# A change to a kernel

A Trainium2 kernel in Tile. Each change is traced through the code before it is run; then its result is given, and at the end why.

## The inputs

From the reference program:

~~~python
D_MODEL = 1024
BATCH = 1
SEQ = 512
DEPTH = 1
D_POOL = D_MODEL // 2
POOL_WINDOWS = (2, 4, 8, 16)
N_POOL_GROUPS = len(POOL_WINDOWS)
POOL_GROUP_DIM = D_POOL // N_POOL_GROUPS
V_HEAD_DIM = 64
N_HEADS = (D_MODEL // 2) // V_HEAD_DIM
D_ATTN = N_HEADS * V_HEAD_DIM
D_MIX = D_POOL + D_ATTN
QK_NOPE_DIM = 64
QK_ROPE_DIM = 32
QK_DIM = QK_NOPE_DIM + QK_ROPE_DIM
Q_LORA_RANK = D_MODEL // 4
KV_LORA_RANK = D_MODEL // 8
ROPE_THETA = 10000.0
Q_BLOCK = 128
D_IN_PROJ = D_POOL + Q_LORA_RANK + KV_LORA_RANK + QK_ROPE_DIM
N_EXPERTS = 32
TOP_K = 4
D_EXPERT = D_MODEL
SWIGLU_ALPHA = 1.702
SWIGLU_LIMIT = 7.0
MOE_BLOCK = 128
RMS_EPS = 1e-6
kernel_name = 'hymba_pool_mla_moe_block'
_drawn_inputs = setup_inputs
def setup_inputs(seed: int = 0) -> dict:
    key = jax.random.key(seed)
    ks = jax.random.split(key, 24)
    L, D, E, F = DEPTH, D_MODEL, N_EXPERTS, D_EXPERT
    nrm = lambda k, shape, fan_in: jax.random.normal(k, shape, jnp.float32) * (fan_in ** -0.5)
    gain = lambda k, shape: 1.0 + 0.05 * jax.random.normal(k, shape, jnp.float32)
    small = lambda k, shape: 0.01 * jax.random.normal(k, shape, jnp.float32)
    x = jax.random.normal(ks[0], (BATCH, SEQ, D), jnp.float32)
    positions = jnp.broadcast_to(jnp.arange(SEQ, dtype=jnp.int32), (BATCH, SEQ))
    return {
        'x': x,
        'positions': positions,
        'g_attn_norm': gain(ks[1], (L, D)),
        'w_in': nrm(ks[2], (L, D, D_IN_PROJ), D),
        'w_pool': nrm(ks[3], (L, N_POOL_GROUPS, POOL_GROUP_DIM, POOL_GROUP_DIM), POOL_GROUP_DIM),
        'b_pool': small(ks[4], (L, N_POOL_GROUPS, POOL_GROUP_DIM)),
        'pool_scale': gain(ks[5], (L, D_POOL)),
        'g_q_a': gain(ks[6], (L, Q_LORA_RANK)),
        'w_q_b': nrm(ks[7], (L, Q_LORA_RANK, N_HEADS * QK_DIM), Q_LORA_RANK),
        'g_kv_a': gain(ks[8], (L, KV_LORA_RANK)),
        'w_kv_b': nrm(ks[9], (L, KV_LORA_RANK, N_HEADS * (QK_NOPE_DIM + V_HEAD_DIM)), KV_LORA_RANK),
        'g_out_pool': gain(ks[10], (L, D_POOL)),
        'g_out_attn': gain(ks[11], (L, D_ATTN)),
        'w_out': nrm(ks[12], (L, D_MIX, D), D_MIX),
        'g_ffn_norm': gain(ks[13], (L, D)),
        'w_router': nrm(ks[14], (L, D, E), D),
        'b_router': small(ks[15], (L, E)),
        'w_gate_up': nrm(ks[16], (L, E, D, 2 * F), D),
        'b_gate_up': small(ks[17], (L, E, 2 * F)),
        'w_down': nrm(ks[18], (L, E, F, D), F),
        'b_down': small(ks[19], (L, E, D)),
        'g_final': gain(ks[20], (D,)),
    }
def setup_inputs(seed=0):
    import zlib
    import numpy as np
    out = dict(_drawn_inputs(seed))
    spreads = {}
    factors = {'b_gate_up': 8.0, 'b_down': 8.0}
    for name, (base, spread) in spreads.items():
        noise = np.random.default_rng([zlib.crc32(name.encode()), seed]).standard_normal(out[name].shape)
        drawn = base * np.exp(spread * noise) if base else spread * noise
        out[name] = __import__('jax').numpy.asarray(drawn.astype(out[name].dtype))
    for name, factor in factors.items():
        out[name] = (out[name] * factor).astype(out[name].dtype)
    return out
~~~

## The kernel

This version passes the check below. Parts that the changes do not touch are left out, as marked.

~~~python
import itertools
from contextlib import ExitStack
import numpy as np
import concourse.bass as bass
import concourse.tile as tile
from concourse import mybir
from concourse._compat import with_exitstack
from concourse.masks import make_identity
F32 = mybir.dt.float32
F32R = mybir.dt.float32r
BF16 = mybir.dt.bfloat16
F16 = mybir.dt.float16
# ... lines 13 to 17 left out
PSUM = bass.MemoryType.PSUM
NOSYNC = mybir.DependencyInfo(mybir.DependencyClass.NoSync, mybir.DependencyReason.DATA)
DRAM = bass.MemoryType.DRAM
P = 128
T = 512
NT = 4
D = 1024
KD = 8
H = 8
E = 32
EPS = 1e-6
WINDOWS = (2, 4, 8, 16)
NRING = 2
# ... lines 31 to 44 stand in the diff
XKV = ("SVSV", "SSSS")
NRAW = 4
NPR = 7
LAGN = 5
C_ATTN, C_FFN, C_QA, C_KVA, C_BPOOL, C_PSC, C_OPOOL, C_OATTN, C_INV, C_SGN, C_E, C_KEY = 0, 8, 16, 18, 19, 23, 27, 31, 35, 36, 37, 38
# ... lines 50 to 59 left out
    for _ in range(3):
# ... lines 61 to 74 left out
    for _ in range(3):
# ... lines 76 to 83 left out
        self.tc, self.engine, self.on = tc, engine, False
# ... lines 85 to 93 left out
def block_kernel(ctx: ExitStack, tc: tile.TileContext, xT, x, pos, vecs, w_in, w_pool, w_qb, w_kvb, w_out,
                 w_router, b_router, w_gate_up, b_gate_up, w_down, b_down, g_final, ranks, out, dbg=None):
    nc = tc.nc
    V, S, G, PE = nc.vector, nc.scalar, nc.gpsimd, InOrder(tc, nc.tensor)
    dma = nc.sync.dma_start
    cst = ctx.enter_context(tc.tile_pool(name="cst", bufs=1))
    ring = ctx.enter_context(tc.tile_pool(name="ring", bufs=NRING))
    qk = ctx.enter_context(tc.tile_pool(name="qk", bufs=4))
    hbp = ctx.enter_context(tc.tile_pool(name="hbp", bufs=2))
# ... lines 103 to 112 left out
    def col(c):
        return cols[:, c:c + 1]
# ... lines 115 to 118 left out
    pools = {"ps": phase_p.enter_context(tc.tile_pool(name="ps", bufs=1, space=PSUM))}
    wv = phase_a.enter_context(tc.tile_pool(name="wv", bufs=1))
    wa = phase_a.enter_context(tc.tile_pool(name="wa", bufs=1))
    wk = phase_a.enter_context(tc.tile_pool(name="wk", bufs=1))
    def scr(name, dt=F32, n=T):
        return wk.tile([P, n], dt, tag="scr", bufs=NSCR, name=name)
    def pt(name, tag="ps", bufs=7):
        return pools["ps"].tile([P, T], F32, tag=tag, bufs=bufs, name=name)
    negmask = wk.tile([P, P], BF16, name="negmask")
    G.memset(negmask, 0.0)
    G.affine_select(out=negmask, in_=negmask, compare_op=ALU.is_ge, fill=-1e30, base=0,
                    pattern=[[-1, P]], channel_multiplier=1)
    onesb = cst.tile([P, P], BF16, name="onesb")
    G.memset(onesb, 1.0)
    triu = cst.tile([P, P], BF16, name="triu")
    G.memset(triu, 1.0)
    G.affine_select(out=triu, in_=triu, compare_op=ALU.is_gt, fill=0.0, base=0, pattern=[[1, P]],
                    channel_multiplier=-1)
    iota_s = cst.tile([P, P], F32, name="iota_s")
    G.iota(iota_s, pattern=[[1, P]], base=1, channel_multiplier=0, allow_small_or_imprecise_dtypes=True)
    iota_p1 = cst.tile([P, 1], F32, name="iota_p1")
# ... lines 140 to 148 stand in the diff
        dma(wraw[key], src)
    def split_w(key, scale=None):
        raw = wraw.pop(key)
        hi = wk.tile([P, T], F32R, tag="whi", bufs=4, name="whi")
        lo = wk.tile([P, T], F32R, tag="wlo", bufs=4, name="wlo")
        if scale is None:
            S.copy(hi, raw)
            (G if key[:2] == ("out", 0) else V).tensor_tensor(lo, raw, hi.bitcast(F32), op=ALU.subtract)
# ... lines 157 to 164 left out
    for k in range(KD):
        xt_raw.append(wk.tile([P, T], F32, tag="pr", bufs=NPR, name="xtraw"))
# ... lines 167 to 173 left out
    for hf in range(2):
        for k in range(2):
            load_w(("q", hf, k), w_qb[k * P:(k + 1) * P, hf * T:(hf + 1) * T])
    load_w(("kv", 1), w_kvb[:, T:2 * T])
    load_w(("pool",), w_pool)
    for z in range(2):
        for c in range(2):
            for k in range(4):
                row = (z * 4 + k) * P
# ... lines 183 to 188 stand in the diff
    tabq = wa.tile([P, T], F32, name="tabq")
    tabk = wa.tile([P, T], F32, name="tabk")
    ang = scr("ang")
    rnd = scr("rnd")
    V.tensor_copy(ang, posi)
    V.tensor_scalar(ang, ang, col(C_INV), None, op0=ALU.mult)
    MAGIC = 12582912.0
    V.tensor_scalar(rnd, ang, float(1.0 / (2 * np.pi)), MAGIC, op0=ALU.mult, op1=ALU.add)
    V.tensor_scalar(rnd, rnd, MAGIC, None, op0=ALU.subtract)
# ... lines 198 to 204 left out
    V.tensor_scalar(ang, ang, col(C_SGN), None, op0=ALU.mult)
# ... lines 206 to 212 left out
    hTs = {p: [qk.tile([P, 4, T], F32R, tag="slot", name=f"hT{p}") for _ in range(2)] for p in "hl"}
# ... lines 214 to 218 left out
    def col_sums(c0, sq, first=True, last=True):
# ... lines 220 to 279 left out
        G.tensor_tensor(sqs[1], sqs[1], sqs[2], op=ALU.add)
# ... lines 281 to 309 left out
    for g, w in enumerate(WINDOWS):
        cur, step, lo_ = us[g], 1, 1
# ... lines 312 to 321 left out
    kTs, qTs = ([qk.tile([P, 4, T], F32, tag="slot", name=name) for _ in range(2)] for name in ("kT", "qT"))
# ... lines 323 to 333 left out
    for hf in range(2):
# ... lines 335 to 366 left out
    def flip(h, qt):
# ... lines 368 to 370 left out
        pr, _ = probs.pop((h, qt))
# ... lines 372 to 404 left out
    def mixer(g, dh, dl):
        pm = pt("pm")
        gs = slice(g * P, (g + 1) * P)
# ... lines 408 to 430 left out
    def out_proj(z, c, tt):
        cs = slice(c * T, (c + 1) * T)
# ... lines 433 to 445 left out
    parts = {}
# ... lines 447 to 459 left out
    def bias_parts(c):
        cs = slice(c * T, (c + 1) * T)
# ... lines 462 to 468 left out
        G.tensor_tensor(braw, braw, bt, op=ALU.subtract)
# ... lines 470 to 474 left out
    for n, u in enumerate(units + [None] * LAG):
# ... lines 476 to 485 left out
        if n >= 2:
            next(fill, None)
    for _ in fill:
        pass
    grms[1] = group_rms(1)
    ss2 = cst.tile([P, NT, 2], F32, name="ss2")
    ms2 = cst.tile([P, NT], F32, name="ms2")
# ... lines 493 to 500 stand in the diff
        if t == NT - 1 and c:
            junk = cst.tile([P, T], BF16, name="junk3")
# ... lines 503 to 505 left out
        ts, k = slice(t, t + 1), 1.0 / (D * SCALE * SCALE)
# ... lines 507 to 511 left out
    def row_parts(t):
        for c in range(2):
            cs = slice(c * T, (c + 1) * T)
# ... lines 515 to 528 left out
    def last_logits(c, t):
# ... lines 530 to 533 left out
        yield
    def choose(a, b, src):
        for t in range(a, b):
            V.scalar_tensor_tensor(logits[:, t, :], src[:, (t - a) * E:(t - a + 1) * E], r2s[:, t:t + 1], br,
# ... lines 538 to 544 stand in the diff
            PE.transpose(tp[:, k * P:(k + 1) * P], y[:, t, (4 * c + k) * P:(4 * c + k + 1) * P], ident)
            yield
        if t == NT - 1 and c:
            xk = cst.tile([P, T], F32, tag="xk3", name="xk3")
# ... lines 549 to 551 left out
        (V.tensor_copy if XKV[c][t] == "V" else S.copy)(xk, tp)
    def places(out_, m, tt=range(NT)):
# ... lines 554 to 559 left out
    oh0 = cst.tile([P, NT, P], F16, name="oh0")
    rows0 = {}
    def first_slots(tt):
# ... lines 563 to 571 stand in the diff
                d = 4 * b + i
                ops = [(t, q) for t in tt for q in range(2)]
                for n, (t, q) in enumerate(ops):
                    PE.matmul(rows0[b][:, i * P:(i + 1) * P], lhsT=hb[q][:, t, d * P:(d + 1) * P], rhs=oh0[:, t, :],
                              start=(tt[0] == 0 and i + n == 0),
                              stop=(tt[-1] == NT - 1 and i == 3 and n == len(ops) - 1))
                yield
# ... lines 579 to 589 left out
        for _ in g:
# ... lines 591 to 594 left out
    pools["ps"] = phase_p.enter_context(tc.tile_pool(name="ps2", bufs=1, space=PSUM, reuse_waits="tile"))
    for b in range(2):
        rows0[b] = pt("rows0", "rows", 2)
# ... lines 598 to 604 left out
        for _ in out_proj(1, 1, [t]):
# ... lines 606 to 626 left out
    phase_a.close()
    sp = ctx.enter_context(tc.tile_pool(name="sp", bufs=4, reuse_waits="tile"))
# ... lines 629 to 634 stand in the diff
    pair = []
    def slot():
        i = nslot[0] % nring
        nslot[0] += 1
        if i == nring - 1:
            if not pair:
                pair.append(hbp.tile([P, 2, D], F32, tag="hb", name="xr"))
            return hbp.tile([P, 2 * D], F32, tag="hb", name="slot")
        return (ring if i < NRING else qk if i < NRING + 4 else ringb).tile([P, 2 * D], F32, tag="slot", name="slot")
    wslots = {}
    lastload = []
    def load_slot(dst, src):
        r = dma(dst, src)
        if lastload:
            tc.add_manual_dep(r.ins, lastload[-1].name, NOSYNC, reason="order of the loads")
        lastload[:] = [r.ins]
    def load_gate_up(r, w, ks=range(KD)):
        for k in ks:
            wslots[r, "gu", k] = slot()
            load_slot(wslots[r, "gu", k], w[k * P:(k + 1) * P, :])
    def load_down(r, w, js=range(KD // 2)):
        for j in js:
            v = slot()
            load_slot(v.rearrange("p (a d) -> p a d", a=2), w[2 * j * P:2 * (j + 1) * P, :].rearrange("(a p) d -> p a d", p=P))
            wslots[r, "dn", j] = v
# ... lines 660 to 665 left out
    wdown = {}
    def load_expert(r, e):
# ... lines 668 to 681 stand in the diff
        for t in range(NT):
            if big(r):
                V.tensor_scalar(oh[:, t, :], iota_s, src[:, t:t + 1], None, op0=ALU.is_equal)
            else:
                V.tensor_scalar(oh[:, t, :].rearrange("p (a b) -> p a b", a=2),
                                iota_s[:, 0:64].unsqueeze(1).to_broadcast([P, 2, 64]), src[:, t:t + 1], None,
# ... lines 688 to 695 stand in the diff
        if big(r):
            V.tensor_scalar(idx, slots[r][:, 5:6], 0.0, None, op0=ALU.max)
        else:
            q = mate(r)
            V.tensor_scalar(idx[0:64], slots[r][0:64, 5:6], 0.0, None, op0=ALU.max)
            V.tensor_scalar(idx[64:P], slots[r if q is None else q][64:P, 5:6], 0.0, None, op0=ALU.max)
        rows[r] = pair[0][:, nfetch[0] % 2, :]
        nfetch[0] += 1
        G.indirect_dma_start(out=rows[r], out_offset=None, in_=hrow,
                             in_offset=bass.IndirectOffsetOnAxis(ap=idx[:, 0:1], axis=0), bounds_check=T - 1,
                             oob_is_err=False)
    def gather(r):
        if big(r):
            hi = mo.tile([P, KD, P], F32R, tag="xgh", bufs=1, name="xgh")
            lo = mo.tile([P, KD, P], F32R, tag="xgl", bufs=1, name="xgl")
            xg[r] = hi, lo
            def split_rows(d, v):
                g = gs[:, d:d + 1]
                S.activation(hi[:, d, :], v, AF.Copy, scale=g)
                V.scalar_tensor_tensor(lo[:, d, :], v, g, hi[:, d, :].bitcast(F32), op0=ALU.mult, op1=ALU.subtract)
        else:
            xs = mo.tile([P, KD, P], F32, tag="xgs", bufs=2, name="xgs")
            xg[r] = xs[:, :, 0:64]
# ... lines 719 to 726 stand in the diff
            pb = bank("m")
            for i in range(4):
                d = 4 * b + i
                PE.transpose(pb[:, i * P:(i + 1) * P], xr[:, d * P:(d + 1) * P], ident)
            v = pb.rearrange("p (a b) -> p a b", b=P)
            if big(r):
                for i in range(4):
                    split_rows(4 * b + i, v[:, i, :])
            else:
                V.tensor_tensor(xs[:, 4 * b:4 * b + 4, :], v, gs[:, 4 * b:4 * b + 4].unsqueeze(2).to_broadcast([P, 4, P]),
                                op=ALU.mult)
            yield
    def slot_info(r, ax=None):
        ax = aux[:, :, r, :] if ax is None else ax
        oh = onehot.pop(r)
        sp = bank("m")
        for t in range(NT):
            PE.matmul(sp[:, 0:4], lhsT=oh[:, t, :], rhs=ax[:, t, :], start=(t == 0), stop=(t == NT - 1))
        sl = mo.tile([P, 7], F32, tag="sl", bufs=8, name="sl")
        V.tensor_copy(sl[:, 0:4], sp[:, 0:4])
        V.tensor_scalar(sl[:, 5:6], sl[:, 0:1], sl[:, 1:2], -1.0, op0=ALU.add, op1=ALU.add)
        V.tensor_scalar(sl[:, 6:7], sl[:, 2:3], sl[:, 3:4], 1.0 / SCALE, op0=ALU.add, op1=ALU.mult)
        slots[r] = sl
# ... lines 750 to 755 left out
    presplit, banks = {}, {}
    nsplit = [0]
    def split_item(r, what, k):
        w = wslots.pop((r, what, k))
        out_ = []
        for hf in range(2):
# ... lines 762 to 779 stand in the diff
            todo = [(hf, c) for hf in range(2) for c in range(2)] if k < KD - 1 else [
                (hf, c) for c in range(2) for hf in range(2)]
            parts = presplit.pop((r, "gu", k))
            for n, (hf, c) in enumerate(todo):
                cs = slice(c * T, (c + 1) * T)
# ... lines 785 to 803 stand in the diff
        u = mo.tile([P, T], F32, tag="au", bufs=2, name="au")
        if gbias is not None:
# ... lines 806 to 808 left out
        V.tensor_scalar(g, gb, 7.0, None, op0=ALU.min)
        S.activation(sg, g, AF.Sigmoid, scale=1.702)
        V.tensor_scalar(u, ub, 7.0, -7.0, op0=ALU.min, op1=ALU.max)
        V.scalar_tensor_tensor(u, u, 1.0, g, op0=ALU.add, op1=ALU.mult)
        V.tensor_tensor(u, u, sg, op=ALU.mult)
# ... lines 814 to 817 left out
    def turn(r, us_):
        if big(r):
            hi = mo.tile([P, KD, P], F32R, tag="ath", bufs=1, name="ath")
            lo = mo.tile([P, KD, P], F32R, tag="atl", bufs=1, name="atl")
            actT[r] = hi, lo
        else:
            at = mo.tile([P, 2, 4, 64], F32, tag="ath" if onx(r) else "ats", bufs=1, name="ats")
            actT[r] = at.rearrange("p a b s -> p (a b) s")
        for c, u in enumerate(us_):
            if c:
                yield
            tp = bank("m")
            for j in range(4):
                PE.transpose(tp[:, j * P:(j + 1) * P], u[:, j * P:(j + 1) * P], ident)
            if big(r):
                v = tp.rearrange("p (a b) -> p a b", b=P)
                S.copy(hi[:, 4 * c:4 * c + 4, :], v)
                V.tensor_tensor(lo[:, 4 * c:4 * c + 4, :], v, hi[:, 4 * c:4 * c + 4, :].bitcast(F32),
# ... lines 836 to 841 stand in the diff
        last = j == KD // 2 - 1
        if big(r):
            hi, lo = actT[r]
            parts = presplit.pop((r, "dn", j))
            for a, (wh, wl) in enumerate(parts):
                k = 2 * j + a
                for n, (s_, m_) in enumerate(((hi, wh), (hi, wl), (lo, wh))):
                    for c in range(2):
                        PE.matmul(banks[r][c], lhsT=s_[:, k, :], rhs=m_[:, c * T:(c + 1) * T],
                                  start=(k == 0 and n == 0), stop=(k == KD - 1 and n == 2))
# ... lines 852 to 856 left out
            yh = mo.tile([P, 2, T], F32R, tag="ybh", bufs=1, name="ybh")
            yl = mo.tile([P, 2, T], F32R, tag="ybl", bufs=1, name="ybl")
# ... lines 859 to 866 left out
        else:
            at, db = actT[r], banks[r][0]
            par = KINDS[:r].count("S") % 2
            w = wslots.pop((r, "dn", j)).rearrange("p (a d) -> p a d", a=2)
            for k in range(2 * j, 2 * j + 2):
                for q in range(2):
                    c = q ^ par
                    PE.matmul(db[64 * q:64 * q + 64, :], lhsT=at[:, k, :], rhs=w[:, k - 2 * j, c * T:(c + 1) * T],
                              start=(k == 0), stop=(k == KD - 1))
# ... lines 876 to 887 stand in the diff
                S.activation(yh[ps_, c], db[ps_, :], AF.Copy, scale=slots[r][ps_, 6:7])
            for ps_, c in places:
                V.scalar_tensor_tensor(yl[ps_, c], db[ps_, :], slots[r][ps_, 6:7], yh[ps_, c].bitcast(F32),
                                       op0=ALU.mult, op1=ALU.subtract)
    def down_last(r, gf):
        at = actT.pop(r)
        yh = mo.tile([P, 2, T], F32R, tag="ybh", bufs=1, name="ybh")
        yl = mo.tile([P, 2, T], F32R, tag="ybl", bufs=1, name="ybl")
        sc = mo.tile([P, T], F32R, tag="sc", bufs=1, name="sc")
        V.tensor_scalar(sc, iota_t, slots[r][:, 5:6], None, op0=ALU.is_equal)
        after = final_norm(gf)
        for c in range(2):
            cs = slice(c * T, (c + 1) * T)
# ... lines 901 to 917 left out
    def combine(keys, with_bias=False, after=None):
        parts = [(c, sc, [v[:, c] for v in yb[key]]) for key in keys for c, sc in enumerate(scat.pop(key))]
        return combine_parts(parts, with_bias, after)
    def combine_parts(parts, with_bias, after):
        for t, c in sorted([(t, c) for t in range(NT) for c in range(2)], key=lambda v: v[after is not None]):
            ts = slice(t * P, (t + 1) * P)
            cs = slice(c * T, (c + 1) * T)
# ... lines 925 to 933 left out
    def spread(gf):
        for c in range(2):
            cs = slice(c * T, (c + 1) * T)
# ... lines 937 to 939 left out
    def final_norm(gf):
# ... lines 941 to 944 left out
        def half(t, c):
            cs = slice(c * T, (c + 1) * T)
# ... lines 947 to 956 left out
            if b == t + 1:
# ... lines 958 to 961 left out
                for q in range(a, b):
                    V.scalar_tensor_tensor(o[q][:, cs], y[:, q, cs], rf[:, q:q + 1], gf[:, cs], op0=ALU.mult,
                                           op1=ALU.mult)
                    S.activation(o[q][:, 0:T], o[q][:, 0:T], AF.Copy, scale=rf[:, q:q + 1])
                    dma(out[q * P:(q + 1) * P, :], o[q])
        return half
# ... lines 968 to 974 stand in the diff
    pools["pm"] = ctx.enter_context(tc.tile_pool(name="pm", bufs=1, space=PSUM, reuse_waits="tile"))
    ix = rp.tile([P, NT, 8], U32, name="ix8")
    for t in range(NT):
        V.max_index(ix[:, t, :], mx[:, t, :], logits[:, t, :])
    ixf = rp.tile([P, NT, 4], F32, name="ixf")
# ... lines 980 to 987 left out
    pw = bank("m")
# ... lines 989 to 992 left out
    maskb = mo.tile([P, NT, 4, E], BF16, tag="ss1", bufs=1, name="maskb")
    V.tensor_copy(maskb, mask.unsqueeze(2).to_broadcast([P, NT, 4, E]))
    cn = bank("m")
# ... lines 996 to 1002 left out
    V.tensor_tensor(ex, mx[:, :, 0:4], mx[:, :, 0:1].to_broadcast([P, NT, 4]), op=ALU.subtract)
    S.activation(ex, ex, AF.Exp)
    den = rp.tile([P, NT], F32, name="den")
    V.tensor_reduce(den, ex, axis=AX.X, op=ALU.add)
    V.reciprocal(den, den)
    V.tensor_tensor(ex, ex, den.unsqueeze(2).to_broadcast([P, NT, 4]), op=ALU.mult)
    V.tensor_tensor(eq, eq, ex.rearrange("p t j -> p (t j)").unsqueeze(2).to_broadcast([P, NT * 4, E]), op=ALU.mult)
# ... lines 1010 to 1017 stand in the diff
            S.copy(bd[:, cs], bdraw[c])
            G.tensor_tensor(bd[32:64, cs], bdraw[c][32:64, :], bd[32:64, cs].bitcast(F32), op=ALU.subtract)
# ... lines 1020 to 1026 stand in the diff
    ove = dr.tile([1, E], I32, name="ove")
    def ordering():
# ... lines 1029 to 1035 stand in the diff
        V.tensor_reduce(rank, gt, axis=AX.X, op=ALU.add)
        m4 = rp.tile([P, E], F32, name="m4")
        V.tensor_scalar(m4, posrank, rank, None, op0=ALU.is_equal)
        mblk = rp.tile([2 * E, 2 * E], F32, name="mblk")
        G.memset(mblk, 0.0)
        V.tensor_copy(mblk[0:E, 0:E], m4[0:E, :])
        V.tensor_copy(mblk[E:2 * E, E:2 * E], m4[E:2 * E, :])
        V.tensor_copy(m4b, m4)
        g3 = mo.tile([P, NT, 3, E], F32R, tag="ss0", bufs=1, name="g3")
        for i in range(2):
            V.tensor_copy(g3[:, :, i, :], pg[:, :, 1, :])
        V.tensor_tensor(g3[:, :, 2, :], pg[:, :, 1, :], g3[:, :, 0, :].bitcast(F32), op=ALU.subtract)
        yield
# ... lines 1049 to 1061 stand in the diff
        pgv = pgo[:, 0:NT * 2 * E].rearrange("p (t a e) -> p t a e", t=NT, a=2)
        V.tensor_copy(posm, pgv[:, :, 0, :])
        ga = rp.tile([P, NT, E], F32, name="ga")
        V.tensor_scalar(ga, pgv[:, :, 1, :], SCALE, None, op0=ALU.mult)
        yield
        for c in range(2):
            S.dma_start(bdraw[c], b_down[:, c * T:(c + 1) * T].unsqueeze(0).to_broadcast([3, E, T]))
# ... lines 1069 to 1073 left out
        yield
        gp = bank("m")
        for t in range(NT):
            PE.transpose(gp[0:96, t * P:(t + 1) * P], g3[:, t].rearrange("p a e -> p (a e)").bitcast(F32), ident)
        S.copy(gT, gp[0:96, :])
# ... lines 1079 to 1086 stand in the diff
        nb4 = rp.tile([P, 4], F32, name="nb4")
        V.tensor_scalar(nb4, iota_t[:, 0:T].rearrange("p (a b) -> p a b", b=P)[:, :, 0], over, None, op0=ALU.is_lt)
        V.tensor_reduce(nblk, nb4, axis=AX.X, op=ALU.add)
# ... lines 1090 to 1096 stand in the diff
        V.tensor_copy(st[:, 0:1], stp[0:E, 0:1])
        V.tensor_tensor(st[:, 1:2], st[:, 0:1], nblk[0:E], op=ALU.add)
        V.scalar_tensor_tensor(st[:, 2:3], st[:, 0:1], -float(P), capc[0:E], op0=ALU.mult, op1=ALU.add)
        V.tensor_copy(nov, stp[0:1, 1:2])
        mov = rp.tile([E, E], F32, name="mov")
        mge = rp.tile([E, E], F32, name="mge")
        V.tensor_scalar(mge, iota_t[0:E, 0:E], st[:, 0:1], None, op0=ALU.is_ge)
        V.scalar_tensor_tensor(mov, iota_t[0:E, 0:E], st[:, 1:2], mge, op0=ALU.is_lt, op1=ALU.mult)
        movb = rp.tile([2 * E, 2 * E], F32, name="movb")
        G.memset(movb, 0.0)
        V.tensor_copy(movb[0:E, 0:E], mov)
        V.tensor_copy(movb[E:2 * E, E:2 * E], mov)
        sbc = rp.tile([E, P], F32, name="sbc")
        V.tensor_copy(sbc, st[:, 2:3].to_broadcast([E, P]))
        yield
        ovp = bank("m")
# ... lines 1113 to 1126 stand in the diff
        V.tensor_copy(ovl[:, :, :, 1], ovv[:, :, :, 1])
        G.dma_start(ovt, ovl.rearrange("p e t a -> p e (t a)"))
# ... lines 1129 to 1140 stand in the diff
            for s, (cost, _) in at.items():
# ... lines 1142 to 1148 stand in the diff
                    nxt.append(((x, y_ + 1, min(gx + 1, GAPX), 0 if ends_product(ty[y_]) else gy, False), short))
                for t, short in nxt:
                    off = t[1] - (len(ty) - GAPEND) * min(1.0, (t[0] - nx) / (ends - nx))
                    if abs(off) > 12:
                        continue
                    c = cost + TURN * (t[4] != was) + SHORT * short + 0.04 * off * off
                    if t not in new or c < new[t][0]:
                        new[t] = c, s
            done.append(new)
            at = new
        end = min((v for v in done[-2]), key=lambda v: done[-2][v][0])
        way = []
        for new in reversed(done[:-1]):
# ... lines 1162 to 1179 stand in the diff
    def later(g, n):
        for _ in range(n):
# ... lines 1182 to 1188 stand in the diff
            groups[r] = [r] + [q for q in (mate(r),) if q is not None]
    def arrive(r):
        for q in groups[r]:
            select(q)
            yield
            slot_info(q)
# ... lines 1195 to 1203 stand in the diff
            load_gate_up(r, wgu[r], [k])
        elif r == E - 1:
            load_down_last(r, wdown[r], k)
        else:
            load_down(r, wdown[r], [k])
    pending = set()
    def marked(key, g):
        pending.add(key)
        def f():
            yield from g
            pending.discard(key)
        return f()
    def firsts(g):
        return plan.index(("gu", g, 0))
# ... lines 1218 to 1232 stand in the diff
            if drain and name not in drain:
                continue
            while q:
                if next(q[0], 0) == 0:
                    q.pop(0)
                elif not drain:
                    break
    loaded, nsp = 0, 0
    rest = ordering()
    next(rest)
    def opening():
# ... lines 1244 to 1269 stand in the diff
        for g, at in turn_at.items():
            if at == i:
                queues["gather"].append(gather(g))
        if (what, r, k) == ("gu", E - 1, 0):
            gf = mo.tile([P, D], F32, tag="xgh", bufs=1, name="gf")
            dma(gf[0:1, :], g_final)
        if k == 0 and what == "gu" and r > 0:
            assert r in xg, (r, i)
        if what == "dn" and k == 0:
            step(("turn x" if onx(r) else "turn y",))
        if what == "dn" and k == KD // 2 - 1:
            while ("b" if big(r) else "s") in pending:
                step()
        if (what, r, k) == ("dn", E - 1, 0):
            step(queues)
            down_last(r, gf)
# ... lines 1286 to 1306 stand in the diff
    lastload.clear()
    nv = nc.values_load(nov[0:1, 0:1], min_val=0, max_val=E)
    with tc.For_i(0, nv, 1) as i:
# ... lines 1310 to 1328 left out
        for _ in gather("o"):
# ... lines 1330 to 1336 left out
        for _ in turn("o", us_):
# ... lines 1338 to 1345 left out
        for _ in combine(["o"], after=final_norm(gf)):
# ... lines 1347 to 1392 left out
~~~

## The check

Each version is built for the chip and then run in the instruction-level simulator with its race detector on. The run must end, and the outputs must be finite and agree with the reference within bounds. A version can fail by a data race, a semaphore race, a deadlock, NaN or inf, wrong values, a read of memory that it has not written, or a refusal by the build. The simulator fills memory that was never written with NaN and refuses most reads of bytes that still belong to an earlier tile. Tile gives a tile its slot at its first write; tiles of one tag take their slots in the order in which the code first writes them, while other ready work may be reordered; a deadlock over slots is found when the kernel is built.

## Change 1, to the kernel above

~~~diff
--- before.py
+++ after.py
@@ -31,14 +31,16 @@
 NRINGB = 2
 BOOST = float(1 << 20)
 SCALE = 1024.0
-KINDS = "BSSS" + "BS" * 12 + "SSSS"
+KINDS = "SS" + "BS" * 12 + "SSSSSS"
 NBIG = KINDS.count("B")
-assert len(KINDS) == 32 and KINDS[0] == "B" and KINDS.endswith("SS") and NBIG % 2 == 1
+NFIX = 2
+assert len(KINDS) == 32 and KINDS.startswith("SS") and KINDS.endswith("SS") and NBIG % 2 == 0
 NSCR = 8
 PNORM = 4
 FILLG = 3
 GAPX, GAPY, GAPN, GAPEND = 5, 2, 1, 3
 TURN, SHORT = 0.2, 3.0
+NFREE = 12
 FILL1 = 2
 FT = 3
 FN = ((0, 1), (1, 3), (1, 3), (3, 4))
@@ -140,9 +142,16 @@
     G.iota(iota_p1, pattern=[[0, 1]], base=1, channel_multiplier=1, allow_small_or_imprecise_dtypes=True)
     posrank = cst.tile([P, E], F32, name="posrank")
     dma(posrank, ranks.partition_broadcast(P))
+    posadd = cst.tile([P, E], F32, name="posadd")
+    G.memset(posadd, 0.0)
+    for r in range(E):
+        if r < NFIX or KINDS[r] == "B":
+            G.memset(posadd[:, r:r + 1], float(-NBIG if r < NFIX else NFIX))
+    G.tensor_tensor(posrank, posrank, posadd, op=ALU.add)
     keyadd = cst.tile([P, E], F32, name="keyadd")
     G.iota(keyadd, pattern=[[-1, E]], base=E - 1, channel_multiplier=0, allow_small_or_imprecise_dtypes=True)
-    G.memset(keyadd[:, 0:1], BOOST)
+    for e in range(NFIX):
+        G.memset(keyadd[:, e:e + 1], BOOST / (1 + e))
     wraw = {}
     def load_w(key, src):
         wraw[key] = wk.tile([P, T], F32, tag="wraw", bufs=NRAW, name="wraw")
@@ -183,6 +192,9 @@
                 load_w(("out", z, c, k), w_out[row:row + P, c * T:(c + 1) * T])
     dma(wr, w_router.rearrange("(k p) e -> p k e", p=P))
     dma(br, b_router.partition_broadcast(P))
+    keycol = cst.tile([P, 1], F32, name="keycol")
+    V.tensor_scalar(keycol, col(C_E), 1.0, BOOST / 2 - (E - 2), op0=ALU.is_equal, op1=ALU.mult)
+    V.tensor_tensor(keycol, keycol, col(C_KEY), op=ALU.add)
     gs = cst.tile([P, KD], F32, name="gs")
     V.tensor_scalar(gs, cols[:, C_FFN:C_FFN + KD], 1.0 / SCALE, None, op0=ALU.mult)
     V.tensor_tensor(wr, wr, gs.unsqueeze(2).to_broadcast([P, KD, E]), op=ALU.mult)
@@ -493,8 +505,8 @@
     r2s = cst.tile([P, NT], F32, name="r2s")
     logits = cst.tile([P, NT, E], F32, name="logits")
     mx = cst.tile([P, NT, 8], F32, name="mx8")
-    mask0 = cst.tile([P, NT, 1], BF16, name="mask0")
-    pos0 = cst.tile([P, NT], F32, name="pos0")
+    mask0 = cst.tile([P, NT, NFIX], BF16, name="mask0")
+    pos0 = cst.tile([P, NT, NFIX], F32, name="pos0")
     hb = [hbp.tile([P, NT, D], F16, tag="hb", name=f"hb{i}") for i in range(2)]
     lg, xks, pw0 = {}, {}, {}
     def row_squares(c, t):
@@ -538,7 +550,8 @@
                                    op0=ALU.mult, op1=ALU.add)
         for t in range(a, b):
             V.max(mx[:, t, :], logits[:, t, :])
-        V.tensor_tensor(mask0[:, a:b, :], logits[:, a:b, 0:1], mx[:, a:b, 3:4], op=ALU.is_ge)
+        V.tensor_tensor(mask0[:, a:b, :], logits[:, a:b, 0:NFIX], mx[:, a:b, 3:4].to_broadcast([P, b - a, NFIX]),
+                        op=ALU.is_ge)
     def flip_rows(c, t):
         tp = pt("tp", bufs=5)
         for k in range(4):
@@ -563,9 +576,12 @@
         a, b = tt[0], tt[-1] + 1
         pw = pt("pw0", bufs=5)
         places(pw, mask0, tt)
-        V.scalar_tensor_tensor(pos0[:, a:b], pw[:, a:b], 1.0, mask0[:, a:b, 0], op0=ALU.add, op1=ALU.mult)
+        V.scalar_tensor_tensor(pos0[:, a:b, :], pw[:, a * NFIX:b * NFIX].rearrange("p (t e) -> p t e", e=NFIX), 1.0,
+                               mask0[:, a:b, :], op0=ALU.add, op1=ALU.mult)
         for t in tt:
-            V.tensor_scalar(oh0[:, t, :], iota_s, pos0[:, t:t + 1], None, op0=ALU.is_equal)
+            for e in range(NFIX):
+                V.tensor_scalar(oh0[:, t, 64 * e:64 * e + 64], iota_s[:, 0:64], pos0[:, t, e:e + 1], None,
+                                op0=ALU.is_equal)
     def first_rows(tt):
         for b in range(2):
             for i in range(4):
@@ -629,6 +645,7 @@
     mo = ctx.enter_context(tc.tile_pool(name="mo", bufs=1, reuse_waits="tile"))
     ringb = ctx.enter_context(tc.tile_pool(name="ringb", bufs=NRINGB, reuse_waits="tile"))
     def bank(tag):
+        import traceback; fr=traceback.extract_stack()[-2]; tt=pools["pm"].tile([P, T], F32, tag=tag, bufs={"x": 4, "y": 2, "m": 2}[tag], name=tag); print("BANK",tag,tt.name if hasattr(tt,"name") else tt,fr.lineno,fr.name,flush=True); return tt
         return pools["pm"].tile([P, T], F32, tag=tag, bufs={"x": 4, "y": 2, "m": 2}[tag], name=tag)
     nslot = [0]
     nring = NRING + 4 + NRINGB + 1
@@ -668,14 +685,12 @@
         gu, wdown[r] = (w[e] if isinstance(e, int) else w[bass.ds(e, 1)].rearrange("a k d -> (a k) d")
                         for w in (w_gate_up, w_down))
         return gu
-    load_gate_up(0, load_expert(0, 0))
-    load_down(0, wdown[0], range(2))
     iota_t = mo.tile([P, T], F32, name="iota_t")
     onehot, slots, xg, yb, scat, actT = {}, {}, {}, {}, {}, {}
     def big(r):
         return r == "o" or KINDS[r] == "B"
     def onx(r):
-        return big(r) or r == E - 1
+        return big(r) or r == 0 or r == E - 1
     def select(r, ovc=None):
         oh = mo.tile([P, NT, P], F16, tag="oh", bufs=2, name="oh")
         src = ovc[:, :, 0] if r == "o" else posm[:, :, r]
@@ -688,8 +703,7 @@
                                 op0=ALU.is_equal)
         onehot[r] = oh
     def mate(r):
-        q = next((q for q in range(r + 1, E) if not big(q)), None)
-        return q
+        return next((q for q in range(r + 1, E) if not big(q)), None)
     rows, nfetch = {}, [0]
     def fetch(r):
         idx = mo.tile([P, 1], I32, tag="idx", bufs=2, name="idx")
@@ -719,8 +733,9 @@
             if mate(r) is not None:
                 xg[mate(r)] = xs[:, :, 64:P]
         if r == 0:
-            for d in range(KD):
-                split_rows(d, rows0[d // 4][:, d % 4 * P:(d % 4 + 1) * P])
+            for b in range(2):
+                V.tensor_tensor(xs[:, 4 * b:4 * b + 4, :], rows0[b].rearrange("p (a b) -> p a b", b=P),
+                                gs[:, 4 * b:4 * b + 4].unsqueeze(2).to_broadcast([P, 4, P]), op=ALU.mult)
             return
         xr = rows.pop(r)
         for b in range(2):
@@ -762,18 +777,19 @@
             out_.append(split(w[:, hf * D:(hf + 1) * D], G if nsplit[0] % 4 == 1 else V))
             nsplit[0] += 1
         presplit[r, what, k] = out_
-    def biases(r, cs, first=True):
+    def fixed(r):
+        return r != "o" and r < NFIX
+    def biases(r, cs):
         for c in cs:
             bs = bias[:, c * T:(c + 1) * T]
             if big(r):
-                PE.matmul(banks[r][c], lhsT=m4b[0:96, r:r + 1].to_broadcast([96, P]), rhs=bs, start=first,
-                          stop=not first)
+                PE.matmul(banks[r][c], lhsT=m4b[0:96, r:r + 1].to_broadcast([96, P]), rhs=bs, start=True, stop=False)
             else:
                 q = 64 * (c % 2)
                 PE.matmul(banks[r][c // 2][q:q + 64, :], lhsT=m4b[0:96, r:r + 1].to_broadcast([96, 64]), rhs=bs,
-                          start=True, stop=False)
+                          start=not fixed(r), stop=fixed(r))
     def gate_up(r, k):
-        first = r == 0 or r == "o"
+        first = r == "o"
         if k == 0:
             banks[r] = [bank("x" if onx(r) else "y") for _ in range(4 if big(r) else 2)]
         if big(r):
@@ -785,19 +801,19 @@
                 if k == 0 and not first:
                     biases(r, [2 * hf + c])
                 mm3(PE, banks[r][2 * hf + c], xg[r][0][:, k, :], xg[r][1][:, k, :], parts[hf][0][:, cs],
-                    parts[hf][1][:, cs], first and k == 0, r != 0 and k == KD - 1)
+                    parts[hf][1][:, cs], first and k == 0, k == KD - 1)
                 if n == 1:
                     yield
         else:
             w = wslots.pop((r, "gu", k))
             for c in range(4):
                 q = 64 * (c % 2)
-                if k == 0 and c % 2 == 0:
+                if k == 0 and c % 2 == 0 and not fixed(r):
                     biases(r, [c, c + 1])
                 PE.matmul(banks[r][c // 2][q:q + 64, :], lhsT=xg[r][:, k, :], rhs=w[:, c * T:(c + 1) * T],
-                          start=False, stop=(k == KD - 1))
-        if r == 0 and k == KD - 1:
-            biases(0, range(4), False)
+                          start=(k == 0 and fixed(r)), stop=(k == KD - 1 and not fixed(r)))
+                if k == KD - 1 and c % 2 == 1 and fixed(r):
+                    biases(r, [c - 1, c])
     def swiglu(gb, ub, gbias=None, ubias=None):
         g = mo.tile([P, T], F32, tag="ag", bufs=1, name="ag")
         sg = mo.tile([P, T], F32, tag="as", bufs=1, name="as")
@@ -836,6 +852,7 @@
                                 op=ALU.subtract)
             else:
                 S.copy(at, tp.rearrange("p (b a s) -> p a b s", b=4, a=2))
+    halfdone = [None]
     def down(r, j):
         if j == 0:
             banks[r] = [bank("x") for _ in range(2)] if big(r) else [bank("y")]
@@ -876,12 +893,18 @@
             if not last:
                 return
             del actT[r], banks[r]
-            if par == 0:
+            if halfdone[0] is None:
                 yb["s"] = (mo.tile([P, 2, T], F32R, tag="ysh", bufs=1, name="ysh"),
                            mo.tile([P, 2, T], F32R, tag="ysl", bufs=1, name="ysl"))
                 scat["s"] = [mo.tile([P, T], F32R, tag=f"ss{c}", bufs=1, name=f"ss{c}") for c in range(2)]
+            halfdone[0] = r if halfdone[0] is None else None
             yh, yl = yb["s"]
             places = [(slice(64 * q, 64 * q + 64), q ^ par) for q in range(2)]
+            if r == E - 2:
+                for (ps_, c) in places:
+                    other = slice(64 - ps_.start, 128 - ps_.start)
+                    for v in (yh[other, c], yl[other, c], scat["s"][c][other, :]):
+                        V.tensor_scalar(v, iota_t[other, :], 0.0, None, op0=ALU.mult)
             for ps_, c in places:
                 V.tensor_scalar(scat["s"][c][ps_, :], iota_t[ps_, :], slots[r][ps_, 5:6], None, op0=ALU.is_equal)
             for ps_, c in places:
@@ -968,7 +991,6 @@
     rt = ExitStack()
     rp = rt.enter_context(tc.tile_pool(name="rp", bufs=1))
     G.iota(iota_t, pattern=[[1, T]], base=0, channel_multiplier=0, allow_small_or_imprecise_dtypes=True)
-    onehot[0] = oh0
     for _ in gather(0):
         pass
     phase_p.close()
@@ -1010,8 +1032,8 @@
     V.tensor_reduce(pg[:, :, 1, :], eq.rearrange("p (t j) e -> p t e j", j=4), axis=AX.X, op=ALU.add)
     if dbg and "pg" in dbg:
         dma(dbg["pg"].rearrange("(t p) a e -> p t a e", p=P), pg)
-    bd = mo.tile([96, D], F32R, tag="ysh", bufs=1, name="bd")
-    bdraw = [mo.tile([96, T], F32, tag=tag, bufs=n, name="bdraw") for tag, n in (("xgs", 2), ("ats", 1))]
+    bd = mo.tile([96, D], F32R, tag="ybh", bufs=1, name="bd")
+    bdraw = [mo.tile([96, T], F32, tag=tag, bufs=n, name="bdraw") for tag, n in (("xgs", 2), ("atl", 1))]
     def bias_down():
         for c in range(2):
             cs = slice(c * T, (c + 1) * T)
@@ -1020,7 +1042,7 @@
     m4b = mo.tile([P, E], BF16, name="m4b")
     eid = mo.tile([1, E], I32, name="eid")
     nov = mo.tile([1, 1], I32, name="nov")
-    gT = mo.tile([96, T], F32R, tag="ss1", bufs=1, name="gT")
+    gT = mo.tile([96, T], F32R, tag="ybl", bufs=1, name="gT")
     posm = mo.tile([P, NT, E], F32, name="posm")
     aux = mo.tile([P, NT, E, 4], F16, name="aux")
     ovt = dr.tile([P, E, 2 * NT], F32, name="ovt")
@@ -1029,7 +1051,7 @@
         keyr = rp.tile([P, E], F32, name="keyr")
         V.scalar_tensor_tensor(keyr, cn[:, 0:E], float(E), keyadd, op0=ALU.mult, op1=ALU.add)
         keyc = rp.tile([P, 1], F32, name="keyc")
-        V.tensor_scalar(keyc, cn[:, E:E + 1], float(E), col(C_KEY), op0=ALU.mult, op1=ALU.add)
+        V.tensor_scalar(keyc, cn[:, E:E + 1], float(E), keycol, op0=ALU.mult, op1=ALU.add)
         rank = rp.tile([P, 1], F32, name="rank")
         gt = rp.tile([P, E], F32, name="gt")
         V.tensor_scalar(gt, keyr, keyc, None, op0=ALU.is_gt)
@@ -1049,13 +1071,13 @@
         eidp = bank("m")
         PE.matmul(eidp[0:1, 0:E], lhsT=cols[0:E, C_E:C_E + 1], rhs=m4[0:E, :], start=True, stop=True)
         V.tensor_copy(eid, eidp[0:1, 0:E])
-        pgp = bank("y")
+        pgp = bank("x")
         for t in range(NT):
             PE.transpose(pgp[0:2 * E, t * P:(t + 1) * P], pg[:, t].rearrange("p a e -> p (a e)"), ident)
         pgT = mo.tile([2 * E, T], F32, tag="sc", bufs=1, name="pgT")
         V.tensor_copy(pgT, pgp[0:2 * E, :])
         yield
-        pgo = bank("y")
+        pgo = bank("x")
         for t in range(NT):
             PE.matmul(pgo[:, t * 2 * E:(t + 1) * 2 * E], lhsT=pgT[:, t * P:(t + 1) * P], rhs=mblk, start=True,
                       stop=True)
@@ -1079,8 +1101,10 @@
         yield
         bias_down()
         capc = rp.tile([P, 1], F32, name="capc")
-        V.tensor_scalar(capc, rank, float(NBIG), 64.0, op0=ALU.is_lt, op1=ALU.mult)
-        V.tensor_scalar(capc, capc, 64.0, None, op0=ALU.add)
+        V.tensor_scalar(capc, rank, float(NFIX + NBIG), 64.0, op0=ALU.is_lt, op1=ALU.mult)
+        capf = rp.tile([P, 1], F32, name="capf")
+        V.tensor_scalar(capf, rank, float(NFIX), -64.0, op0=ALU.is_lt, op1=ALU.mult)
+        V.scalar_tensor_tensor(capc, capc, 64.0, capf, op0=ALU.add, op1=ALU.add)
         over = rp.tile([P, 1], F32, name="over")
         V.tensor_tensor(over, cn[:, E:E + 1], capc, op=ALU.subtract)
         nblk = rp.tile([P, 1], F32, name="nblk")
@@ -1090,7 +1114,7 @@
         nblkb = rp.tile([P, 1], BF16, name="nblkb")
         V.tensor_copy(nblkb, nblk)
         yield
-        stp = bank("y")
+        stp = bank("x")
         PE.matmul(stp[0:E, 0:1], lhsT=triu[0:E, 0:E], rhs=nblkb[0:E], start=True, stop=True)
         PE.matmul(stp[0:1, 1:2], lhsT=onesb[0:E, 0:1], rhs=nblkb[0:E], start=True, stop=True)
         st = rp.tile([E, 3], F32, name="ovst")
@@ -1113,14 +1137,14 @@
         for t in range(NT):
             PE.matmul(ovp[:, t * 2 * E:(t + 1) * 2 * E], lhsT=pgT[:, t * P:(t + 1) * P], rhs=movb, start=True,
                       stop=True)
-        ovs = bank("y")
+        ovs = bank("x")
         PE.matmul(ovs[:, 0:E], lhsT=sbc, rhs=mov, start=True, stop=True)
         PE.matmul(ovs[0:1, E:2 * E], lhsT=cols[0:E, C_E:C_E + 1], rhs=mov, start=True, stop=True)
         obase = rp.tile([P, E], F32, name="obase")
         V.scalar_tensor_tensor(obase, iota_t[:, 0:E], float(P), ovs[:, 0:E], op0=ALU.mult, op1=ALU.add)
         ove_s = rp.tile([1, E], I32, name="ove_s")
         V.tensor_copy(ove_s, ovs[0:1, E:2 * E])
-        ovl = mo.tile([P, E, NT, 2], F32, tag="ats", bufs=1, name="ovl")
+        ovl = mo.tile([P, E, NT, 2], F32, tag="atl", bufs=1, name="ovl")
         ovv = ovp[:, 0:NT * 2 * E].rearrange("p (t a e) -> p e t a", t=NT, a=2)
         V.tensor_tensor(ovl[:, :, :, 0], ovv[:, :, :, 0], obase.unsqueeze(2).to_broadcast([P, E, NT]),
                         op=ALU.subtract)
@@ -1129,12 +1153,12 @@
         G.dma_start(ove, ove_s)
     def items(r):
         return [("gu", r, k) for k in range(KD)] + [("dn", r, j) for j in range(KD // 2)]
-    tx = [v for r in range(E) if big(r) or r == E - 1 for v in items(r)]
-    ty = [v for r in range(E) if not big(r) and r < E - 1 for v in items(r)]
+    tx = [v for r in range(E) if onx(r) for v in items(r)]
+    ty = [v for r in range(E) if not onx(r) for v in items(r)]
     def ends_product(v):
         return v[2] == (KD if v[0] == "gu" else KD // 2) - 1
     def interleave(nx, ny, ends):
-        at = {(nx, ny, 0, GAPY, True): (0.0, None)}
+        at = {(nx, ny, GAPX, GAPY, True): (0.0, None)}
         done = []
         while at:
             new = {}
@@ -1142,7 +1166,7 @@
                 x, y_, gx, gy, was = s
                 nxt = []
                 if x < len(tx) and (x != ends or y_ == len(ty)):
-                    short = max(0, {("gu", 0): GAPN, ("dn", 0): GAPX}.get((tx[x][0], tx[x][2]), 0) - gx)
+                    short = max(0, {("gu", 0): GAPN, ("dn", 0): GAPX if big(tx[x][1]) else GAPY + 1}.get((tx[x][0], tx[x][2]), 0) - gx)
                     nxt.append(((x + 1, y_, 0 if ends_product(tx[x]) else gx, min(gy + 1, GAPY), True), short))
                 if y_ < len(ty):
                     short = max(0, {("gu", 0): GAPN, ("dn", 0): GAPY}.get((ty[y_][0], ty[y_][2]), 0) - gy)
@@ -1162,18 +1186,20 @@
             way.append(end[4])
             end = new[end][1]
         return way[::-1]
-    blocks, nx, ny = [tx[:KD]], KD, 0
-    for onx_, run_ in itertools.groupby(interleave(KD, 0, len(tx) - KD // 2)):
+    blocks, nx, ny = [], 0, 0
+    for onx_, run_ in itertools.groupby(interleave(0, 0, len(tx) - KD // 2)):
         n = len(list(run_))
         blocks.append(tx[nx:nx + n] if onx_ else ty[ny:ny + n])
         nx, ny = (nx + n, ny) if onx_ else (nx, ny + n)
     plan = [v for b in blocks for v in b]
     assert sorted(plan) == sorted(tx + ty)
     xorder = [v for v in plan if big(v[1])]
-    loads = xorder[:2]
-    for v in plan:
+    loads = []
+    for i, v in enumerate(plan):
         if not big(v[1]):
             loads.append(v)
+            if v == ("dn", 0, KD // 2 - 1):
+                loads += xorder[:2]
         else:
             loads += xorder[xorder.index(v) + 2:xorder.index(v) + 3]
     assert sorted(loads) == sorted(plan)
@@ -1182,7 +1208,7 @@
             yield
         yield from g
     groups = {}
-    for r in range(1, E):
+    for r in range(NFIX, E):
         if big(r):
             groups[r] = [r]
         elif KINDS[:r].count("S") % 2 == 0:
@@ -1195,9 +1221,9 @@
         fetch(r)
     wgu = {}
     def load(what, r, k):
-        if r == 0 and (what == "gu" or k < 2):
-            return
-        if r and r not in wgu:
+        if r < NFIX and r not in wgu:
+            wgu[r] = load_expert(r, r)
+        if r not in wgu:
             with tc.issue_after(lastload[-1]):
                 wgu[r] = load_expert(r, nc.sync.value_load(eid[0:1, r:r + 1], min_val=0, max_val=E - 1))
         if what == "gu":
@@ -1218,15 +1244,12 @@
     fetch_at, turn_at = {}, {}
     bigs = [r for r in range(E) if big(r)]
     for g in groups:
-        if g == 1:
-            continue
-        if g == bigs[1]:
-            turn_at[g] = KD + 2
-            continue
-        turn_at[g] = firsts(g) - 7
-        if big(g):
+        turn_at[g] = max(firsts(g) - 7, 0)
+        if big(g) and g != bigs[0]:
             turn_at[g] = max(turn_at[g], plan.index(("gu", bigs[bigs.index(g) - 1], KD - 1)) + 2)
-        fetch_at[g] = max(KD, turn_at[g] - 12)
+        if g > NFIX + 1:
+            fetch_at[g] = turn_at[g] - 12
+            assert fetch_at[g] > KD, g
     queues = {"turn x": [], "turn y": [], "gather": [], "arrive": [], "rest": []}
     def step(drain=None):
         for name, q in queues.items():
@@ -1244,26 +1267,24 @@
         for _ in range(3):
             next(rest)
             yield
-        yield from arrive(1)
-        yield
-        yield from arrive(bigs[1])
-        yield
-        slot_info(0)
-        yield
+        for g in range(NFIX, NFIX + 2):
+            yield from arrive(g)
+            yield
+        for r in range(NFIX):
+            select(r)
+            yield
+            slot_info(r)
+            yield
         yield from rest
-        yield from gather(1)
+    queues["rest"].append(opening())
     for i, (what, r, k) in enumerate(plan):
-        PE.on = i >= KD
-        if i == 1:
-            queues["rest"].append(opening())
-        while i > 2 and loaded < min(i + 14, len(loads)):
+        PE.on = i >= NFREE
+        while loaded < min(i + (14 if i > 2 else 9), len(loads)):
             load(*loads[loaded])
             loaded += 1
         if big(r):
             n = xorder.index((what, r, k))
-            while nsp <= min(n, len(xorder) - 1):
-                split_item(xorder[nsp][1], xorder[nsp][0], xorder[nsp][2])
-                nsp += 1
+            assert n < nsp
         for g, at in fetch_at.items():
             if at == i:
                 queues["arrive"].append(arrive(g))
@@ -1286,21 +1307,19 @@
             break
         for _ in gate_up(r, k) if what == "gu" else down(r, k):
             step()
-        if big(r) and nsp < len(xorder) and nsp <= n + 2:
-            while nsp < len(xorder) and nsp <= n + 2:
-                split_item(xorder[nsp][1], xorder[nsp][0], xorder[nsp][2])
-                nsp += 1
+        ahead = n + 3 if big(r) else 2 if (what, r, k) == ("dn", 0, KD // 2 - 2) else 0
+        for v in xorder[nsp:ahead]:
+            split_item(v[1], v[0], v[2])
+        nsp = max(nsp, min(ahead, len(xorder)))
         if what == "gu" and k == KD - 1:
-            if r == 0:
-                step(("rest",))
             if r == E - 1:
                 spread(gf)
             queues["turn x" if onx(r) else "turn y"].append(later(turn(r, act(r)), 3))
-        if what == "dn" and k == KD // 2 - 1:
+        if what == "dn" and k == KD // 2 - 1 and r < E - 2:
             if big(r):
-                queues["rest"].append(later(marked("b", combine([r], r == 0)), 3))
-            elif KINDS[:r + 1].count("S") % 2 == 0 and r != ty[-1][1]:
-                queues["rest"].append(later(marked("s", combine(["s"])), 3))
+                queues["rest"].append(later(marked("b", combine([r])), 3))
+            elif halfdone[0] is None:
+                queues["rest"].append(later(marked("s", combine(["s"], r < NFIX)), 3))
         step()
     rt.close()
     PE.on = False
~~~

### Trace

1. Diff in order:
 - `KINDS`, `NFIX`, asserts: "SS" + 24 + 6 = 32, NBIG = 12.
 - `posadd`, `keyadd`, `keycol`: rank arithmetic in `cst`.
 - `mask0`, `pos0`, `oh0`: two experts, 64 columns each.
 - `bank`: a print, same tile call.
 - First loads move into the main loop (slot ring of 9).
 - `onx(0)` becomes true; `gather(0)` writes `xgs`.
 - `biases`, `gate_up`: fixed experts add the bias last.
 - `down`: `halfdone`, zeroed halves at r = 30.
 - `bd`, `gT`, `bdraw[1]`, `ovl`: new tags `ybh`, `ybl`, `atl`.
 - `pgp`, `pgo`, `stp`, `ovs`: bank tag x.
 - `capf`; `tx`/`ty`, `interleave`, `loads`, groups, opening, `NFREE`, splits.

2. Ranks. `keyadd` gives e=0 2^20 and e=1 2^19; counts times 32 stay at or below 16384, so ranks 0 and 1 are fixed. `keycol` adds 2^19 - 30 to `C_KEY`; with E-1-e = 30 there it equals the row key. The host's values for `C_KEY` and `ranks` are not printed. Capacity: rank < 2 gives 64+64-64 = 64, rank < 14 gives 128, others 64. This matches the slots.

3. First rows. `oh0[:, t, 64*e:64*e+64]` for e = 0, 1 fills all 128 columns before `first_rows` reads them. `gather(0)` multiplies `rows0` (PSUM) by `gs` (SBUF) on VectorE: one PSUM input, legal. `xg[0]` and `xg[1]` are the halves of that `xs`. The body of `places` is left out.

4. Fixed biases. At k = 0, c = 0 starts partitions 0-63 and c = 1 starts 64-127 of the same bank. The Trainium skill's PSUM page says a start clears the bank on the written quadrants only, so the two starts do not harm one another. The bias lands at k = 7 with `start=not fixed(r)` false and so adds. Its `m4b` is written by the `next(rest)` before the loop.

5. Loads. At i = 0 nine loads fill the ring; the ninth takes an `hb` slot. The 18th, at i = 4, takes the other. Does `xr` (first written by the first `fetch`, after about five steps) starve? It waits for the ninth load's matmul, plan item 8, which needs no fetched row. No cycle there. `eid` is written by the opening's early steps, while the first load for r >= 2 comes near load 24, at i of about 10.

6. Splits. `xorder[:2]` is loaded just after ("dn",0,3) and split at ("dn",0,2); the 14-item lead covers that distance. `assert n < nsp` holds with nsp = 2 at n = 0.

7. Tags. `bd` in `ybh` is read by the first `combine(["s"], True)` and released before expert 2 writes `yh`. `bdraw[1]`, `ovl`, then expert 2's `lo` follow each other in `atl`. `xgs` has two buffers: `xs(0)`, `bdraw[0]`, then `xs(3)`, which waits until one of the two slots is free. These close in order.

8. PSUM x. Expert 0 takes two of four x banks; `pgp`, `pgo`, `stp`, `ovs` are short-lived. The opening needs 16 steps, one per small item, and reaches `ovs` near i = 15; expert 2's four banks begin near i = 28. Nothing is held across.

9. PSUM y has two banks. Expert 0 is on the x stream for gate_up, but `down` still says `banks[r] = [bank("x") for _ in range(2)] if big(r) else [bank("y")]`. So dn 0 takes one y bank. On the y stream, expert 1's gate_up takes two, its down one, and expert 3's gate_up two again. Can gu 3 begin while dn 0 still holds its bank?

10. First order of writes in y: gu 1 (A, B), then dn 1 and dn 0 in A and B, then gu 3 (both). `gate_up(3, 0)` touches both banks at k = 0 through `biases(r, [c, c + 1])` for c = 0 and c = 2. It needs dn 1 and dn 0 both finished and evacuated. dn 0 finishes only after ("dn",0,3). `PE.on = i >= NFREE` puts PE in code order from item 12. If the plan puts ("gu",3,0) before ("dn",0,3), the matmul waits for one that stands behind it on the same engine.

11. The plan. len(tx) = 14*12 = 168, len(ty) = 18*12 = 216, ends = 164, so the path follows y = 213/164 x, about 1.30x, at 0.04 off² a step and 0.2 a turn. ("gu",3,0) is the step y 12 to 13; ("dn",0,3) is the step x 11 to 12. At x = 12 the ideal y is 15.6, so a balanced path starts gu 3 near x = 10.

12. Gaps: dn 0 needs gx >= 3, so three y items after x = 8; dn 1 needs gy >= 2 after y = 8. A natural route is (6,8), xx to (8,8), then y items to (8,12). From there to (12,16):
 - xxxx yyyy has offs 0.3, -1, -2.3, -3.6, -2.6, -1.6, -0.6, 0.4: about 1.16 plus two turns, 1.56.
 - xx yy xx yy has offs 0.3, -1, 0, 1, -0.3, -1.6, -0.6, 0.4: about 0.21 plus four turns, 1.01.
 - xxx yyyy x costs about 0.47 plus three turns, 1.07.
 gu 3's own gap, gy >= 1, is met by any x after y = 12. No term in `nxt` ties gu 3 to the end of dn 0. The cheap paths all put ("gu",3,0) ahead of ("dn",0,3).

13. Could the scheduler rescue this by reordering? Not past item 12 on PE; ("gu",3,0) lies near item 22. The ("dn",0,3) matmuls are ordered after it, its bank is freed only after them, and the y pool has no third slot. `InOrder`'s body is left out, but its name and the `PE.on` switch give this meaning. The full optimum was not enumerated over all 384 items, so a path with four x items together remains possible.

14. The tail. At r = 30 the unused halves of `yh`, `yl` and `scat` are zeroed, so no unwritten bytes are read there; `halfdone` starts a new pair at r = 30. `E - 1` goes to `down_last`, as its x place requires.

15. Weighing: values, tags and operands trace consistently. The open fault is the y banks: dn 0 shares two banks with the y stream while the interleaver counts it as x. The forecast is a cycle over slots, found when the kernel is built; the remaining chance of a pass is that the path search happens to finish dn 0 before gu 3 begins.

Verdict before the run: it deadlocks (chance of passing: 23 in 100).

### Result

The version deadlocked.

~~~text
DeadlockException: Deadlock detected!
Tile ss1_3026 (needed by I-3028, InstTensorScalarPtr from kernel.py::909) is waiting for a slot of tag 'ss1' (without tag= or offset=, a tile's tag is its name) of pool 'mo' (bufs=1); all of that tag's slots are held by ss1_2652.
Tile oh_3175 (needed by I-3176, InstTensorScalarPtr from kernel.py::701) is waiting for a slot of tag 'oh' (without tag= or offset=, a tile's tag is its name) of pool 'mo' (bufs=2); all of that tag's slots are held by oh_2977, oh_3148.
Tile ss0_3025 (needed by I-3027, InstTensorScalarPtr from kernel.py::909) is waiting for a slot of tag 'ss0' (without tag= or offset=, a tile's tag is its name) of pool 'mo' (bufs=1); all of that tag's slots are held by ss0_2651.
Tile slot_2630 (needed by I-2631, InstDMACopy from kernel.py::664) is waiting for a slot of tag 'slot' (without tag= or offset=, a tile's tag is its name) of pool 'qk' (bufs=4); all of that tag's slots are held by slot_2441, slot_2456, slot_2611, slot_2624.
Tile y_2675 (needed by I-2680, InstMatmult from kernel.py::90) is waiting for a slot of tag 'y' (without tag= or offset=, a tile's tag is its name) of pool 'pm' (bufs=2); all of that tag's slots are held by y_2661, y_2674.
If the tiles on a line above must be live at the same time, raise bufs= for their tag or give some of them another tag.
  line 1408, in kernel: with tile.TileContext(nc, schedule_with_timeline_sim=True) as tc:
~~~

## Trying a fix

Steps 9, 10 and 13 found it: `y_2675` waits for a third bank while `y_2661` is likely down 0's and `y_2674` is expert 3's first bank. The ss0, ss1, oh and slot waits stand behind it. Down 0 needs a bank of its own stream, tag x.

~~~diff
--- before.py
+++ after.py
@@ -856,5 +856,5 @@
     def down(r, j):
         if j == 0:
-            banks[r] = [bank("x") for _ in range(2)] if big(r) else [bank("y")]
+            banks[r] = [bank("x") for _ in range(2)] if big(r) else [bank("x" if onx(r) else "y")]
         last = j == KD // 2 - 1
         if big(r):
~~~

With down 0 on x, the y stream alone shares the two y banks up to expert 3's gate product, so expert 3's gate product waits only for down 1, which stands earlier. On x, expert 0's two gate banks are freed before down 0 needs one, and down 0 ends before expert 2 takes four. The risk is `ovs` falling inside expert 2's gate product, or a wrong value or race in the later plan that the deadlock hid. A pass is more likely than not. Chance of passing: 70 in 100.

The patched version passed the check.

The pass confirms that taking expert 0's down bank from `x` cures the deadlock, and that nothing it hid fails the check; the patched version was not run on a chip. That `y_2674` is expert 3's first bank stays a guess, since the plan was not enumerated and the message names no expert. The edit keeps the change and adds only expert 0's down product to the users of `x`. That the y stream alone shares the two `y` banks up to there rests in part on left-out lines, among them those of `down_last`, `combine_parts` and `spread`.

## Why change 1 failed

The rule, that a tile waits until a slot of its tag is free, is in the message. Before the change every expert on the x stream was big except the last, whose down product goes through `down_last`, so testing `big(r)` in `down` chose the stream's own tag. The new `KINDS` makes expert 0 small, the added `r == 0` in `onx` keeps it on the x stream, and no term in `interleave` counts the bank it takes from the other.

On a chip. The build stops while the instructions are being ordered, so no program exists and nothing reaches a chip.

The trace in hindsight. The trace's forecast was right. Step 9 decided it, by setting `onx(0)` against the unchanged `bank("y")` in `down`; step 10 gave the cycle.
Step 1 is false where it says that `onx(0)` becomes true: expert 0 was big before the change, so `onx(0)` was true already, and what changed is that `big(0)` is now false.
Steps 11 and 12 estimated the path without a full search, and step 13 rested on the left-out `InOrder` body. The result settles that both `y` slots were held. That expert 0's down bank was one holder follows from the patched version, which moves that bank alone.

To carry over. When a change alters the kind or the stream of a unit of work among interleaved streams, check every allocation the unit makes, later phases included. With an in-order engine, one that takes a slot of another stream's tag is safe only if the tag has slots enough for the tiles that must be live at the same time or the plan frees the slots in time, since a tag shared across streams can otherwise close a cycle.
